# Strassen ring, `back`: when the first output block of each quad in a group is handed to its consumer

A Trainium2 kernel in Tile, reviewed for correctness before it was run.

## The reference

~~~python
import math
import jax, jax.numpy as jnp
from jax import lax
import numpy as np
D_MODEL = 1024
BATCH = 1
SEQ = 2048
DEPTH = 1
N_Q_HEADS = 16
N_KV_HEADS = 2
HEAD_DIM = 64
Q_GROUP = N_Q_HEADS // N_KV_HEADS
ATTN_WIDTH = N_Q_HEADS * HEAD_DIM
KV_WIDTH = N_KV_HEADS * HEAD_DIM
WINDOW = 128
BLOCK = 128
NEG_INF = -1e30
NUM_BUCKETS = 32
MAX_DISTANCE = 128
POOL_WINDOWS = (2, 4, 8, 16)
N_POOL_GROUPS = 4
POOL_WIDTH = D_MODEL
POOL_GROUP_WIDTH = POOL_WIDTH // N_POOL_GROUPS
DEEPNORM_ALPHA = (2 * DEPTH) ** 0.25
DEEPNORM_BETA = (8 * DEPTH) ** -0.25
LN_EPS = 1e-5
SPLITS = (ATTN_WIDTH, KV_WIDTH, KV_WIDTH, ATTN_WIDTH, POOL_WIDTH, POOL_WIDTH, D_MODEL, D_MODEL)
IN_WIDTH = sum(SPLITS)
kernel_name = "hybrid_swa_sink_pool_deepnorm_adaln"
def layer_norm(x, gain, bias):
    xf = x.astype(jnp.float32)
    mu = jnp.mean(xf, axis=-1, keepdims=True)
    var = jnp.mean(jnp.square(xf - mu), axis=-1, keepdims=True)
    y = (xf - mu) * lax.rsqrt(var + LN_EPS)
    return (y * gain.astype(jnp.float32) + bias.astype(jnp.float32)).astype(x.dtype)
def t5_causal_bucket(dist):
    max_exact = NUM_BUCKETS // 2
    is_small = dist < max_exact
    d = jnp.maximum(dist, 1).astype(jnp.float32)
    large = max_exact + (jnp.log(d / max_exact) / math.log(MAX_DISTANCE / max_exact)
                         * (NUM_BUCKETS - max_exact)).astype(jnp.int32)
    large = jnp.minimum(large, NUM_BUCKETS - 1)
    return jnp.where(is_small, dist, large)
def band_structure(n_blocks, rel_bias):
    q_loc = jnp.arange(BLOCK)[:, None]
    k_loc = jnp.arange(2 * BLOCK)[None, :]
    dist = q_loc + BLOCK - k_loc
    in_window = (dist >= 0) & (dist < WINDOW)
    key_exists = (jnp.arange(n_blocks)[:, None, None] > 0) | (k_loc[None] >= BLOCK)
    mask = in_window[None] & key_exists
    bucket = t5_causal_bucket(jnp.maximum(dist, 0))
    bias = rel_bias.astype(jnp.float32)[bucket]
    bias = jnp.transpose(bias, (2, 0, 1)).reshape(N_KV_HEADS, Q_GROUP, BLOCK, 2 * BLOCK)
    return mask, bias
def sliding_window_sink_attention(q, k, v, sinks, bias, mask):
    B, S, _ = q.shape
    nb = S // BLOCK
    qb = q.reshape(B, nb, BLOCK, N_KV_HEADS, Q_GROUP, HEAD_DIM)
    def band(t):
        t = t.reshape(B, S, N_KV_HEADS, HEAD_DIM)
        t = jnp.pad(t, ((0, 0), (BLOCK, 0), (0, 0), (0, 0)))
        t = t.reshape(B, nb + 1, BLOCK, N_KV_HEADS, HEAD_DIM)
        return jnp.concatenate([t[:, :-1], t[:, 1:]], axis=2)
    kb, vb = band(k), band(v)
    logits = jnp.einsum('bnqhgd,bnkhd->bnhgqk', qb, kb).astype(jnp.float32) * (HEAD_DIM ** -0.5) + bias
    logits = jnp.where(mask[None, :, None, None], logits, NEG_INF)
    sink = jnp.broadcast_to(sinks.astype(jnp.float32).reshape(N_KV_HEADS, Q_GROUP, 1, 1),
                            logits.shape[:-1] + (1,))
    probs = jax.nn.softmax(jnp.concatenate([logits, sink], axis=-1), axis=-1)[..., :-1]
    out = jnp.einsum('bnhgqk,bnkhd->bnqhgd', probs.astype(v.dtype), vb)
    return out.reshape(B, S, ATTN_WIDTH)
def multiscale_causal_pool(u):
    B, S, _ = u.shape
    ug = u.reshape(B, S, N_POOL_GROUPS, POOL_GROUP_WIDTH).astype(jnp.float32)
    cs = jnp.concatenate([jnp.zeros((B, 1, N_POOL_GROUPS, POOL_GROUP_WIDTH), jnp.float32),
                          jnp.cumsum(ug, axis=1)], axis=1)
    outs = []
    for gi, w in enumerate(POOL_WINDOWS):
        csg = cs[:, :, gi]
        lo = jnp.pad(csg, ((0, 0), (w - 1, 0), (0, 0)))[:, :S]
        count = jnp.minimum(jnp.arange(1, S + 1), w).astype(jnp.float32)[None, :, None]
        outs.append((csg[:, 1:] - lo) / count - ug[:, :, gi])
    return jnp.stack(outs, axis=2).astype(u.dtype)
def setup_inputs(seed: int = 0) -> dict:
    key = jax.random.key(seed)
    ks = jax.random.split(key, 16)
    f32 = jnp.float32
    n = lambda k, shape: jax.random.normal(k, shape, f32)
    return {
        "x": n(ks[0], (BATCH, SEQ, D_MODEL)),
        "c": n(ks[1], (BATCH, D_MODEL)),
        "rel_bias": 0.5 * n(ks[2], (NUM_BUCKETS, N_Q_HEADS)),
        "w_ada": 0.1 * D_MODEL ** -0.5 * n(ks[3], (DEPTH, D_MODEL, 3 * D_MODEL)),
        "b_ada": 0.01 * n(ks[4], (DEPTH, 3 * D_MODEL)),
        "w_in": D_MODEL ** -0.5 * n(ks[5], (DEPTH, D_MODEL, IN_WIDTH)),
        "sinks": n(ks[6], (DEPTH, N_Q_HEADS)),
        "w_pool_mix": POOL_GROUP_WIDTH ** -0.5 * n(ks[7], (DEPTH, N_POOL_GROUPS, POOL_GROUP_WIDTH, POOL_GROUP_WIDTH)),
        "pool_scale": 1.0 + 0.1 * n(ks[8], (DEPTH, POOL_WIDTH)),
        "w_attn_proj": DEEPNORM_BETA * ATTN_WIDTH ** -0.5 * n(ks[9], (DEPTH, ATTN_WIDTH, D_MODEL)),
        "w_pool_proj": DEEPNORM_BETA * POOL_WIDTH ** -0.5 * n(ks[10], (DEPTH, POOL_WIDTH, D_MODEL)),
        "w_out": DEEPNORM_BETA * D_MODEL ** -0.5 * n(ks[11], (DEPTH, D_MODEL, D_MODEL)),
        "ln_gain": 1.0 + 0.02 * n(ks[12], (DEPTH, D_MODEL)),
        "ln_bias": 0.02 * n(ks[13], (DEPTH, D_MODEL)),
    }
def reference(x, c, rel_bias, w_ada, b_ada, w_in, sinks, w_pool_mix, pool_scale,
              w_attn_proj, w_pool_proj, w_out, ln_gain, ln_bias):
    B, S, _ = x.shape
    mask, bias = band_structure(S // BLOCK, rel_bias)
    offsets = [int(o) for o in np.cumsum(SPLITS)[:-1]]
    for l in range(DEPTH):
        mod = jax.nn.silu(c) @ w_ada[l] + b_ada[l]
        shift, scale, gate = jnp.split(mod, 3, axis=-1)
        u = x * (1.0 + scale[:, None, :]) + shift[:, None, :]
        h = u @ w_in[l]
        q, k, v, a_gate, p_in, p_gate, m_a, m_p = jnp.split(h, offsets, axis=-1)
        a = sliding_window_sink_attention(q, k, v, sinks[l], bias, mask) * jax.nn.silu(a_gate)
        a = a @ w_attn_proj[l]
        p = jnp.einsum('bsgc,gcd->bsgd', multiscale_causal_pool(p_in), w_pool_mix[l]).reshape(B, S, POOL_WIDTH)
        p = (p * pool_scale[l]) * jax.nn.silu(p_gate)
        p = p @ w_pool_proj[l]
        y = jax.nn.sigmoid(m_a) * a + jax.nn.sigmoid(m_p) * p
        y = (y @ w_out[l]) * (1.0 + gate[:, None, :])
        x = layer_norm(DEEPNORM_ALPHA * x + y, ln_gain[l], ln_bias[l])
    return x
_drawn_inputs = setup_inputs
def setup_inputs(seed=0):
    import zlib
    import numpy as np
    out = dict(_drawn_inputs(seed))
    spreads = {}
    factors = {'c': 4.439,
     'rel_bias': 8.0,
     'w_ada': 4.447,
     'b_ada': 8.0,
     'sinks': 8.0,
     'pool_scale': 7.063,
     'w_attn_proj': 3.191,
     'ln_gain': 2.89,
     'ln_bias': 2.747}
    for name, (base, spread) in spreads.items():
        noise = np.random.default_rng([zlib.crc32(name.encode()), seed]).standard_normal(out[name].shape)
        drawn = base * np.exp(spread * noise) if base else spread * noise
        out[name] = __import__('jax').numpy.asarray(drawn.astype(out[name].dtype))
    for name, factor in factors.items():
        out[name] = (out[name] * factor).astype(out[name].dtype)
    return out
~~~

## The kernel before

This version passed the check below.

Parts that the change does not touch are left out, as marked.

~~~python
import math
from contextlib import ExitStack
from itertools import cycle
import numpy as np
import concourse.bass as bass
import concourse.tile as tile
from concourse import mybir
from concourse.masks import make_identity
from concourse._compat import with_exitstack
F32 = mybir.dt.float32
F32R = mybir.dt.float32r
AF = mybir.ActivationFunctionType
ALU = mybir.AluOpType
PSUM = bass.MemoryType.PSUM
DRAM = bass.MemoryType.DRAM
P = 128
D = 1024
S = 2048
KT = D // P
CH = 512
NCH = S // CH
NB = CH // P
HEADS = 16
HD = 64
WIN = 128
BUCKETS = 32
MAX_DIST = 128
BIG = 1.0e30
ALPHA = 2.0 ** 0.25
EPS = 1e-5
POOL_W = (2, 4, 8, 16)
ET = 384
TQ, TK, TV, TAG, TPG, TMA, TMP = 0, 8, 9, 10, 18, 26, 34
# ... lines 34 to 70 left out
):
    nc = tc.nc
    pe, act, dve, pool, sp = (Ordered(tc, e) for e in (nc.tensor, nc.scalar, nc.vector, nc.gpsimd, nc.sync))
    dp = ctx.enter_context(tc.tile_pool(name="dp", bufs=1, space=DRAM))
    cp = ctx.enter_context(tc.tile_pool(name="cp", bufs=1))
    ps = ctx.enter_context(tc.tile_pool(name="ps", bufs=1, space=PSUM))
    wp = ctx.enter_context(tc.tile_pool(name="wp", bufs=1))
    def set_tile(pl, n):
        return pl.tile([P, 4, 2, CH], F32R, tag=f"set_{n}", name=f"set_{n}")
    sets = {n: set_tile(cp, n) for n in ("B11", "T1", "B21")}
    ident = cp.tile([P, P], F32, name="ident")
    mod = cp.tile([P, 24], F32, name="mod")
    nsink = cp.tile([P, HEADS], F32, name="nsink")
    psc = cp.tile([P, KT], F32, name="psc")
    carry = cp.tile([P, KT, 16], F32, name="carry")
    fix = cp.tile([P, 4, 16], F32, name="fix")
    mhalf = cp.tile([P, 1], F32, name="mhalf")
    warm = cp.tile([P, 1], F32, name="warm")
    wmix_d = dp.tile([KT, P, 2, KT, P], F32, name="wmix_d")
    e_d = dp.tile([HEADS, ET], F32, name="e_d")
    e_rep = dp.tile([P, HEADS, ET], F32, name="e_rep")
    gate_d = dp.tile([KT, P], F32, name="gate_d")
    set_names = ("B11", "T1", "T2", "B21", "T3", "B22", "T4", "B12")
    def set_store(name):
        return {n: dp.tile([2, P, 2, CH], F32, name=f"{name}_{n}") for n in set_names}
    def split_store(name):
        return {n: dp.tile([4, P, 2, CH], F32, name=f"{name}_{n}_split") for n in set_names}
    b12_d = dp.tile([2, P, 2, CH], F32, name="b12_d")
    u1_d = split_store("u1")
    wo_d = split_store("wo")
    ain0_d = split_store("ain0")
    ain_d = [set_store(f"ain{s}") for s in range(2)]
    pin_d = [set_store(f"pin{s}") for s in range(2)]
    gates_d = {n: dp.tile([2, KT, 2, P, CH], F32, name=f"{n}_d") for n in ("ag", "pg", "ma", "mp")}
    y_d = dp.tile([S // P, P, KT, P], F32, name="y_d")
    def cols(t, n):
        return t[:, n * CH : (n + 1) * CH]
    def as32(ap):
        return ap.bitcast(F32)
    def low(engine, dst, src, hi):
        engine.tensor_tensor(dst, src, as32(hi), ALU.subtract)
    def mm(*args, **kw):
        pe.matmul(*args, **kw)
    def mm3(acc, whi, wlo, uhi, ulo, start, stop, **kw):
        mm(acc, whi, uhi, start=start, stop=False, **kw)
        mm(acc, whi, ulo, start=False, stop=False, **kw)
        mm(acc, wlo, uhi, start=False, stop=stop, **kw)
    def bank(tag="mm"):
        return ps.tile([P, CH], F32, tag=tag, bufs={"mm": 4, "lg": 2, "pt": 1, "pv": 1}[tag], name=tag)
    class Pools:
        def __init__(self, name, **bufs):
            self.name, self.bufs, self.turns = name, bufs, {}
        def __enter__(self):
            self.stack = ExitStack()
            self.t = self.stack.enter_context(tc.tile_pool(name=self.name, bufs=1, reuse_waits="tile"))
            return self
        def __exit__(self, *e):
            self.stack.close()
        def weights(self):
            return wp.tile([P, 4, CH], F32, tag="W", bufs=2, name="W")
        def last(self, own):
            return (self.t if own else wp).tile([P, CH], F32, tag="A22", bufs=2, name="A22")
        def split(self):
            return wp.tile([P, D], F32R, tag="wset", bufs=4, name="w_set")
        def turn_of(self, ring):
            return next(self.turns[ring]) if ring in self.turns else None
        def spare(self, dt=F32):
            room = self.turn_of("spare")
            if room is not None:
                return room
            return self.t.tile([P, D], dt, tag="spare", bufs=self.bufs["spare"], name="spare")
        def c(self, name="c", dt=F32, tag="c"):
            return self.t.tile([P, CH], dt, tag=tag, bufs=self.bufs[tag], name=name)
        def p(self, name):
            return self.c(name, tag="p")
    def split_set(name, i, src, n=1, eng=None):
        a, d = eng or (nc.scalar, nc.vector)
        t = sets[name]
        dst = t[:, i : i + n]
        hi, lo = dst[:, :, 0, :], dst[:, :, 1, :]
        if n == 1:
            hi, lo = t[:, i, 0, :], t[:, i, 1, :]
        a.copy(hi, src)
        low(d, lo, src, hi)
    def build(ph, name, half, src):
        r = ph.spare()
        nc.sync.dma_start(r, src[half].rearrange("p a b -> p (a b)"))
        split_set(name, 2 * half, r.rearrange("p (a b) -> p a b", a=2), 2)
    def fill_set(name, half, src, eng=None):
        dst = as32(sets[name][:, 2 * half : 2 * half + 2])
        (eng or nc.sync).dma_start(dst, src[2 * half : 2 * half + 2].rearrange("i p h c -> p i h c"))
    def put(q, store, name, i, src):
        q.dma_start(store[name][i // 2, :, i % 2, :], src)
    def kept_parts(ph, dst, src):
        t = []
        def split():
            at = ph.turn_of("parts")
            if at:
                t.extend(cols(rooms["k"], n + 2) for n in at)
            else:
                t.extend(ph.c(n, F32R) for n in ("k_hi", "k_lo"))
            act.copy(t[0], src())
            low(dve, t[1], src(), t[0])
        def keep():
            for h in range(2):
                sp.dma_start(dst[:, h, :], as32(t[h]))
        return split, keep
    def sums_to(ph, store, i, load, work, b12):
        b = []
        def x(r, c):
            return b[r][:, c * CH : (c + 1) * CH]
        def fetch():
            b.extend((ph.spare(), ph.spare()))
            b.reverse()
            for r in (1, 0):
                load(b[r], r)
        def sub(out, a, c):
            return lambda: pool.tensor_tensor(x(*out), x(*a), x(*c), ALU.subtract)
        todo = [(0, fetch), (3, lambda: work(b[0], 0)), (3.5, lambda: work(b[1], 1))]
        todo += [(at, sub(*z)) for at, z in (
            (7.5, ((0, 1), (0, 1), (0, 0))),
            (9, ((1, 1), (1, 1), (0, 1))),
            (10.5, ((1, 0), (1, 0), (1, 1))),
            (12, ((0, 0), (1, 1), (0, 0))),
        )]
        for at, name, z in (
            (4, "B11", (0, 0)), (4.7, "B12", (0, 1)), (5.4, "B21", (1, 0)), (6.1, "B22", (1, 1)),
            (8.5, "T1", (0, 1)), (10, "T2", (1, 1)), (11.5, "T4", (1, 0)), (13, "T3", (0, 0)),
        ):
            if b12 or name != "B12":
                split, keep = kept_parts(ph, store[name][i], lambda z=z: x(*z))
                todo += [(at, split), (at + 1, keep)]
        return sorted(todo, key=lambda t: t[0])
    def resplit(ph, name, half):
        r = []
        def fetch():
            r.append(ph.spare())
            sp.dma_start(r[0], ain_d[0][name][half].rearrange("p a b -> p (a b)"))
        todo = [(0, fetch)]
        for j in range(2):
            split, keep = kept_parts(ph, ain0_d[name][2 * half + j], lambda j=j: r[0][:, j * CH : (j + 1) * CH])
            todo += [(3 + j, split), (4 + j, keep)]
        return todo
    class Quad:
        def __init__(self, srcs, consume):
            self.srcs, self.consume = srcs, consume
        def load(self, ph, own, q=nc.sync, e=nc.gpsimd):
            self.w, self.a22 = ph.weights(), ph.last(own)
            x = self.w
            q.dma_start(x[:, 2, :], self.srcs[1][:, 0:CH])
            q.dma_start(self.a22, self.srcs[1][:, CH:])
            q.dma_start(x[:, 0::3, :], by_two(self.srcs[0]))
            if e is not None:
                self.sum1(e)
        def sum1(self, e):
            e.tensor_tensor(self.w[:, 1, :], self.w[:, 2, :], self.a22, ALU.add)
        def mid(self, e=nc.gpsimd):
            x = self.w
            e.tensor_tensor(x[:, 1, :], x[:, 1, :], x[:, 0, :], ALU.subtract)
            e.tensor_tensor(x[:, 2, :], x[:, 0, :], x[:, 2, :], ALU.subtract)
        def late(self, e=nc.gpsimd):
            x = self.w
            e.tensor_tensor(x[:, 3, :], x[:, 3, :], x[:, 1, :], ALU.subtract)
        def first(self):
            return self.w[:, 0:2]
        def second(self):
            return self.w[:, 1::2]
        def third(self):
            return self.w[:, 2:4]
    def halves(hi, lo):
        return [(hi[:, x * CH : (x + 1) * CH], lo[:, x * CH : (x + 1) * CH]) for x in range(2)]
    def by_two(t):
        return t.rearrange("p (a c) -> p a c", a=2)
    def pair_split(ph, raw, a=nc.scalar, d=nc.vector):
        hi, lo = ph.split(), ph.split()
        a.copy(by_two(hi), raw)
        low(d, by_two(lo), raw, by_two(hi))
        return halves(hi, lo)
    def half_split(ph, raw):
        s = ph.split()
        hi, lo = s[:, 0:CH], s[:, CH:]
        nc.scalar.copy(hi, raw)
        low(nc.vector, lo, raw, hi)
        return hi, lo
    def product(acc, w, name, first=False, i0=0, i1=4):
        t = sets[name]
        hi, lo = w
        for i in range(i0, i1):
            cols = slice(i * P, (i + 1) * P)
            mm3(
                acc,
                hi[:, cols],
                lo[:, cols],
                t[:, i, 0, :],
                t[:, i, 1, :],
                first and i == 0,
                i == 3,
                skip_group_check=True,
            )
    def front(ph, q, tick):
        w = pair_split(ph, q.first())
        q.mid()
        a, b = bank(), bank()
        product(a, w[0], "B11", True)
        tick()
        product(b, w[1], "T1", True)
        tick()
        return a, b, None, None
    def back(ph, grp, opened, nxt, own, tick, b22_first=False):
        st = []
        for q, (a, b, c, w, *copy) in zip(grp, opened):
            p5 = ph.p("p5")
            if w is None:
                c = bank("lg")
                nc.scalar.copy(c, a)
                nc.scalar.copy(p5, b)
                w = pair_split(ph, q.second())[::-1]
                q.late()
                product(c, w[1], "T2")
            else:
                u2 = copy[0] if copy else ph.p("u2")
                if not copy:
                    nc.scalar.copy(u2, a)
                if c is None:
                    c = bank("lg")
                    product(c, w[1], "T2", True)
                nc.vector.tensor_tensor(c, c, u2, ALU.add)
                nc.scalar.copy(p5, b)
            tick()
            nc.vector.tensor_tensor(b, c, p5, ALU.add)
            if not copy:
                product(a, w[0], "B21")
            tick()
            q.consume(ph, 0, 0, a)
            st.append((q, b, c, p5))
        w = {}
        def ask(q):
            defer(1, lambda: q.load(ph, own, sp if b22_first else nc.sync, None))
            defer(3, lambda: q.sum1(nc.gpsimd))
        def third(x):
            w[x] = pair_split(ph, st[x][0].third())[::-1]
            if x < len(nxt):
                ask(nxt[x])
        def with_t3(x):
            q, b, c, p5 = st[x]
            product(c, w[x][1], "T3")
            tick()
            nc.vector.tensor_tensor(p5, c, p5, ALU.add)
            q.consume(ph, 1, 1, p5)
        def with_b22(x):
            q, b, c, p5 = st[x]
            product(b, w[x][0], "B22")
            tick()
            q.consume(ph, 0, 1, b)
        if b22_first:
            for x in range(len(st)):
                third(x)
                with_b22(x)
            for x in range(len(st)):
                with_t3(x)
        else:
            for x in range(len(st)):
                third(x)
                with_t3(x)
                with_b22(x)
        for q in nxt[len(st) :]:
            ask(q)
        for q, b, c, p5 in st:
            w = half_split(ph, q.a22)
            product(c, w, "T4")
            tick()
            q.consume(ph, 1, 0, c)
    now, due = [0], []
    def defer(ticks, f):
        due.append((now[0] + ticks, len(due), f))
    def run_due(every=False):
        while due and (every or any(d[0] <= now[0] for d in due)):
            d = min(due, key=lambda d: d[:2])
            due.remove(d)
            d[2]()
    def ring(ph, groups, opened, hooks, nxt, after, b22_first=False):
        pos = [0, 0]
        def tick():
            for f in hooks.get((pos[0], pos[1]), ()):
                f()
            for f in hooks.get((pos[0] - len(groups), pos[1]), ()):
                f()
            pos[1] += 1
            now[0] += 1
            run_due()
        for gi, grp in enumerate(groups):
            pos[:] = [gi, 0]
            own = gi % 2 == 0 and gi + 1 < len(groups)
            back(ph, grp, opened, (groups + [nxt])[gi + 1], own, tick, b22_first and gi == 0)
            if gi + 1 < len(groups):
                opened = [front(ph, q, tick) for q in groups[gi + 1]]
        result = after(tick) if after else None
        if not (after and nxt):
            run_due(True)
        return result
    def steps(hooks, groups, start, todo):
        sizes = [5 * len(g) + 2 * len(n) for g, n in zip(groups, groups[1:] + [[]])]
        for offset, f in todo:
            gi, at = 0, int(start + offset)
            while at >= sizes[gi]:
                at -= sizes[gi]
                gi += 1
            hooks.setdefault((gi, at), []).append(f)
    PLAN = (
        (0, "B11", 0), (1, "B11", 1), (2, "T1", 0), (4, "T1", 1), (5, "T2", 0), (6, "T2", 1), (8, "B21", 0),
        (9, "B21", 1), (11, "T3", 0), (12, "T3", 1), (14, "B22", 0), (15, "B22", 1), (17, "T4", 0), (18, "T4", 1),
    )
    SPLIT_AT = (1, 2, 3, 4, 6, 7, 8, 9, 11, 12, 14, 15, 16, 17)
    def set_steps(ph, store):
        if store["B11"].shape[0] == 4:
            return [(p, lambda n=n, h=h: fill_set(n, h, store[n])) for p, n, h in PLAN]
        raw, todo = {}, []
        def fetch(k):
            name, half = PLAN[k][1:]
            raw[k] = ph.spare()
            sp.dma_start(raw[k], store[name][half].rearrange("p a b -> p (a b)"))
        def split(k):
            name, half = PLAN[k][1:]
            split_set(name, 2 * half, by_two(raw[k]), 2, (act, dve))
        for k, at in enumerate(SPLIT_AT):
            if k < 2:
                todo.append((0, lambda k=k: fetch(k)))
            todo.append((at, lambda k=k: split(k)))
            if k + 2 < len(SPLIT_AT):
                todo.append((at, lambda k=k: fetch(k + 2)))
        return todo
    def planned(hooks, ph, store, last, pending={}):
        if last:
            pending["steps"] = set_steps(ph, store)
        for p, f in pending["steps"]:
            if (p < 14) == last:
                hooks.setdefault((-1, p) if last else (0, p - 14), []).append(f)
        return hooks
    def kv_quad(s):
        vts = []
        def consume(ph, mi, t, src):
            if mi == 0:
                if s == 0 and t == 0:
                    place_kv(ph)
                take_k(s, t, src)
            else:
                vt = ph.c("vt")
                nc.scalar.copy(vt, src)
                vts.append((t, vt))
        def turn(i):
            if s > 0 and i == 0:
                nc.vector.tensor_copy(vv[:, 0], vv[:, 2 * NB])
            turn_v(*vts[i])
        return Quad((win[TK], win[TV]), consume), turn
    def gate_quad(s, name, base, m, kind):
        def consume(ph, mi, t, src):
            g = ph.c("sig")
            nc.scalar.activation(g, src, AF.Sigmoid)
            if kind == "silu":
                nc.vector.tensor_tensor(g, g, src, ALU.mult)
            elif kind == "scaled":
                nc.vector.scalar_tensor_tensor(g, src, psc[:, m + mi : m + mi + 1], g, ALU.mult, ALU.mult)
            defer(2, lambda: sp.dma_start(gates_d[name][s, m + mi, t], g))
        return Quad((win[base + m], win[base + m + 1]), consume)
    def wide(ph, i):
        return ph.t.tile([P, D], F32, tag=f"wide{i}", bufs=1, name=f"wide{i}")
    def attn_quad(s, m):
        def consume(ph, mi, t, src):
            k = m + mi
            g = ph.c("ga")
            nc.sync.dma_start(g, gates_d["ma"][s, k, t])
            if k not in ta:
                ta[k] = wide(ph, k)
            nc.vector.tensor_tensor(ta[k][:, t * CH : (t + 1) * CH], src, g, ALU.mult)
        return Quad((wap[m], wap[m + 1]), consume)
    def pool_quad(s, m):
        def consume(ph, mi, t, src):
            g = ph.c("gp")
            nc.sync.dma_start(g, gates_d["mp"][s, m + mi, t])
            nc.vector.tensor_tensor(g, src, g, ALU.mult)
            dst = ta[m + mi][:, t * CH : (t + 1) * CH]
            nc.gpsimd.tensor_tensor(dst, g, dst, ALU.add)
            k = 8 * s + 4 * t
            to = y_d[k : k + 4, :, m + mi, :].rearrange("s p q -> p s q")
            defer(3, lambda: sp.dma_start(to, dst.rearrange("p (s q) -> p s q", s=4)))
        return Quad((wpp[m], wpp[m + 1]), consume)
    zs = {}
    def load_z(ph, row):
        if row < S // P:
            zs[row] = [wide(ph, 2 + row % 6), 0]
            sp.dma_start(zs[row][0], xr[row * P : (row + 1) * P, :])
    def norm_row(ph, row, z):
        def small(name):
            return ph.t.tile([P, 1], F32, tag=name, bufs=2, name=name)
        total, mean, down, rs = (small(x) for x in ("total", "mean", "down", "rs"))
        def sums():
            act.activation(z, z, AF.Copy, accum_out=total)
        def squares():
            dve.tensor_scalar(mean, total, 1.0 / D, None, ALU.mult)
            dve.tensor_scalar(down, total, -1.0 / D, None, ALU.mult)
            act.activation(ph.spare(), z, AF.Square, bias=down, accum_out=rs)
        def power():
            dve.tensor_scalar(rs, rs, 1.0 / D, EPS, ALU.mult, ALU.add)
            pool.tensor_tensor(rs, rs, mhalf, ALU.pow)
            dve.scalar_tensor_tensor(z, z, mean, vec["gain"], ALU.subtract, ALU.mult)
        def scale():
            dve.scalar_tensor_tensor(z, z, rs, vec["lnb"], ALU.mult, ALU.add)
        def store():
            sp.dma_start(out[row * P : (row + 1) * P, :], z)
            defer(3, lambda: load_z(ph, row + 6))
        for at, f in ((1, sums), (2, squares), (3, power), (4, scale), (6, store)):
            defer(at, f)
    def last_stats(row, n, zn):
        nc.vector.bn_stats(carry[:, row - 12, 6 * n : 6 * n + 6], zn)
    def last_norm(row, z):
        st, mv, rs = (carry[:, row - 12, a:b] for a, b in ((0, 12), (12, 14), (14, 15)))
        nc.vector.bn_aggr(mv, st)
        nc.vector.tensor_scalar(rs, mv[:, 1:2], EPS, None, ALU.add)
        nc.gpsimd.tensor_tensor(rs, rs, mhalf, ALU.pow)
        nc.vector.scalar_tensor_tensor(z, z, mv[:, 0:1], vec["gain"], ALU.subtract, ALU.mult)
        for n, q in enumerate((nc.sync, nc.scalar)):
            zn = cols(z, n)
            nc.vector.scalar_tensor_tensor(zn, zn, rs, cols(vec["lnb"], n), ALU.mult, ALU.add)
            q.dma_start(out[row * P : (row + 1) * P, n * CH : (n + 1) * CH], zn)
    def out_quad(k):
        def consume(ph, mi, n, src):
            row = k + mi
            z, n_done = zs[row]
            zs[row][1] += 1
            zn = cols(z, n)
            nc.vector.scalar_tensor_tensor(zn, zn, ALPHA, src, ALU.mult, ALU.add)
            if row > 12:
                last_stats(row, n, zn)
            if n_done:
                if row > 12:
                    last_norm(row, z)
                else:
                    norm_row(ph, row, z)
        return Quad(tuple(y_d[k + i].rearrange("p k q -> p (k q)") for i in range(2)), consume)
    def turn_v(t, vt):
        vtp = bank(("pt", "pv")[t]).rearrange("p (b a d) -> p b a d", b=NB, a=2)
        for b in range(NB):
            pe.transpose(vtp[:, b].rearrange("p a d -> p (a d)"), vt[:, b * P : (b + 1) * P], ident)
        dst = vv[:, 1 + NB * t : 1 + NB * (t + 1)]
        nc.scalar.copy(dst[:, :, :, 0:HD], vtp)
        for kv in range(2):
            low(nc.vector, dst[:, :, kv, HD:], vtp[:, :, kv, :], dst[:, :, kv, 0:HD])
    def take_k(s, t, kp):
# ... lines 519 to 521 left out
        for kv in range(2):
            src = kp[kv * HD : kv * HD + HD, :]
            for half in (kv, 1 - kv):
                dst = kk[half * HD : half * HD + HD, kv, :, c0 : c0 + CH]
                nc.scalar.copy(dst[:, 0, :], src)
                low(nc.vector, dst[:, 1, :], src, kk[kv * HD : kv * HD + HD, kv, 0, c0 : c0 + CH])
    def bias_rows():
        room = cp.tile([P, 4 * D], F32, tag="set_T2", name="head_T2")
# ... lines 530 to 557 left out
    def first_q(ph, turn=None):
        raw, hi, lo = ph.spare(), ph.split(), ph.split()
        nc.sync.dma_start(raw, win[TQ])
        nc.scalar.copy(hi, raw)
        low(nc.vector, lo, raw, hi)
        accs = []
# ... lines 564 to 570 left out
    def attention(ph, s, q0, nxt):
# ... lines 572 to 574 left out
        def ld(name, src):
            x = tp.tile([P, CH], F32, tag="ld", bufs=3, name=name)
# ... lines 577 to 588 left out
        def take_q(acc):
            qs = tp.tile([P, 2, CH], F32R, tag="qs", bufs=3, name="qs")
# ... lines 591 to 599 left out
        def bias_tile(j):
            bt = tp.tile([P, 2, 2 * P], F32, tag="bt", bufs=2, name="bt")
# ... lines 602 to 604 left out
        def pool_sums(m, t, acc):
            g = m // 2
            w = POOL_W[g]
            vb = tp.tile([P, 16 + CH], F32, tag="vb", bufs=1, name="vb")
            act.copy(vb[:, 16:], acc)
            act.copy(vb[:, 0:16], carry[:, m, :])
            act.copy(carry[:, m, :], acc[:, CH - 16 :])
            cur, k = vb, 1
            while k < w:
                nx = tp.tile([P, 16 + CH], F32, tag="nxt", bufs=3, name="nxt")
# ... lines 615 to 663 left out
        def turn_mms(L, k0):
            pt = ps.tile([P, 2, 2, P], F32, tag="pt", bufs=1, name="pt")
# ... lines 666 to 680 left out
        N = KT * 2 * NB
        U = 2 * NB
        def stage(kind, half, t):
            return tp.tile([P, CH], F32, tag=f"{kind}{half}{t}", bufs=1, name=f"{kind}{half}{t}")
# ... lines 685 to 693 left out
        def early_hi(x, which):
            hi, lo = ph.split(), ph.split()
            pre[x, which] = hi, lo
            act.copy(by_two(hi), nxt_group[x].second() if which else nxt_group[x].first())
        def early_lo(x, which):
            hi, lo = pre[x, which]
# ... lines 700 to 717 left out
        for n in range(N + 5):
# ... lines 719 to 728 left out
            if n - 3 in pvs:
                pv = pvs.pop(n - 3)
                jj, tt, bb = (n - 3) // U, (n - 3) // NB % 2, (n - 3) % NB
                if bb == 0:
                    outs[jj, tt] = tp.tile([P, CH], F32, tag="o", bufs=2, name="o")
                if bb == 1:
                    ags[jj, tt] = ld("ag", gates_d["ag"][s, jj, tt])
                o2 = tp.tile([HD, 2, P], F32, tag="o2", bufs=2, name="o2")
                act.copy(o2, pv[HD:])
                for h in range(2):
                    dve.tensor_tensor(
# ... lines 740 to 744 left out
            if pt is not None:
                h0 = k0 // P
                pth = tp.tile([P, 2, 2, P], F32R, tag="pth", bufs=1, name="pth")
                ptl = tp.tile([P, 2, 2, P], F32R, tag="ptl", bufs=1, name="ptl")
                act.copy(pth[:, h0:], pt[:, h0:])
            if n < N:
                lg, c0 = lgs.pop(n)
                L = tp.tile([P, 2, 260], F32, tag="L", bufs=3, name="L")
                nm = tp.tile([P, 2], F32, tag="nm", bufs=4, name="nm")
                sm = tp.tile([P, 2], F32, tag="sm", bufs=4, name="sm")
                act.copy(L[:, :, 256], nsink[:, 2 * j : 2 * j + 2])
                for h in range(2):
                    dve.tensor_tensor_reduce(
# ... lines 758 to 794 left out
            if w in tiles and tiles[w][0] is not None:
                raw, hi, lo = tiles[w]
                if n % 4 == 1:
                    act.copy(by_two(hi), raw)
                if n % 4 == 2:
                    low(pool, by_two(lo), raw, by_two(hi))
# ... lines 801 to 805 left out
            for what in puts:
                put(pool if n >= 64 else sp, *what)
            puts.clear()
            for at, x, which in ((57, 0, 0), (60, 1, 0), (62, 0, 1), (64, 1, 1)):
                if n == at:
# ... lines 811 to 815 left out
            if n == 64:
                opened[0].append(nxt_group[0].w[:, 0, :])
                act.copy(opened[0][4], opened[0][0])
            for st in range(2):
                if n % U == 3 + 2 * st and (j, st) in sums:
# ... lines 821 to 849 left out
    def fold_parts(ph, g):
# ... lines 851 to 857 left out
        def split(half):
            if half == 0:
                for n in ("mhi", "mlo"):
                    m.append(wp.tile([P, CH], F32R, tag="A22", bufs=2, name=n))
                act.copy(m[0], r[0])
                low(dve, m[1], r[0], m[0])
            w[:] = (cols2(rooms["k"], n) for n in range(2))
            act.copy(w[0], r[1 + half])
            low(dve, w[1], r[1 + half], w[0])
        accs = []
# ... lines 868 to 878 left out
        def keep():
            for k, acc in accs:
                src = acc.rearrange("p e (m d) -> p e m d", m=2)
                st = [ph.c(n, F32R).rearrange("p (m e d) -> p m e d", m=2, e=2) for n in ("st_hi", "st_lo")]
                by = [x.rearrange("p m e d -> p e m d") for x in st]
                act.copy(by[0], src)
                low(dve, by[1], src, by[0])
                for hl in range(2):
                    dst = wmix_d[2 * g : 2 * g + 2, :, hl, k : k + 2, :].rearrange("m p k d -> p m k d")
                    pool.dma_start(dst, as32(st[hl]))
            accs.clear()
        return (
            (0, lambda: fetch(0)),
# ... lines 892 to 918 left out
    def head(ph):
        ct = ph.t.tile([P, KT], F32, tag="ct", bufs=1, name="ct")
        sg = ph.t.tile([P, KT], F32, tag="sg", bufs=1, name="sg")
        cb = ph.t.tile([P, D], F32, tag="cb", bufs=1, name="cb")
        big = kvp.tile([P, 4 * (P + 2 * CH)], F32, tag="kk", name="head_kk")
        small = kvp.tile([P, 2 * (2 * NB + 1) * P], F32, tag="vv", name="head_vv")
        early = [pl.tile([P, 4 * D], F32, tag=f"set_{n}", name=f"head_{n}") for n, pl in (("B22", cp), ("T3", ph.t), ("T4", ph.t))]
# ... lines 926 to 1014 left out
        def second_pair(x):
            o, u2 = opened[x], ph.p("u2")
            o[2:] = bank("lg"), pair_split(ph, grp[x].second(), act, dve)[::-1], u2
            act.copy(u2, o[0])
        def more(x, name, i0, i1):
            a, b, c, w, _ = opened[x]
# ... lines 1021 to 1095 left out
    def second_phase(ph, opened, groups, turn):
# ... lines 1097 to 1099 left out
        cb = ph.t.tile([P, D], F32, tag="cb", bufs=1, name="cb")
# ... lines 1101 to 1129 left out
    def place_kv(ph):
        nonlocal kk, vv
        ph.turns.clear()
        kk = kvp.tile([P, 2, 2, P + 2 * CH], F32R, tag="kk", name="kk")
        vv = kvp.tile([P, 2 * NB + 1, 2, P], F32R, tag="vv", name="vv")
# ... lines 1135 to 1137 left out
    kvp = kv_stack.enter_context(tc.tile_pool(name="kvp", bufs=1))
# ... lines 1139 to 1141 left out
    with Pools("g0", spare=2, p=2, c=5) as ph:
        started = head(ph)
        rooms["k"] = kvp.tile([P, 4 * (P + 2 * CH)], F32R, tag="kk", name="room_k")
        rooms["v"] = kvp.tile([P, 2 * (2 * NB + 1) * P], F32, tag="vv", name="room_v")
# ... lines 1146 to 1159 left out
    with Pools("mix", spare=2, p=2, c=5) as ph:
# ... lines 1161 to 1169 left out
        for i, (groups, store) in enumerate(phases):
# ... lines 1171 to 1184 left out
            if i in (2, 4):
                ta.clear()
            if i == 3:
                def vectors():
# ... lines 1189 to 1194 left out
_INS = ['xt', 'xr', 'c', 'ccol', 'relT', 'wadat', 'wada', 'bada', 'win', 'wpt', 'sinks', 'mix', 'pscale', 'wap', 'wpp', 'wout', 'gain', 'lnb']
_OUT = (S, D)
def kernel(**inputs):
# ... lines 1198 to 1229 left out
    for name in _INS:
        v = np.ascontiguousarray(laid[name])
        arrays[f"in_{name}_dram"] = v
        args.append(nc.dram_tensor(f"in_{name}_dram", v.shape, mybir.dt.from_np(v.dtype), kind="ExternalInput").ap())
    args.append(nc.dram_tensor("out_0_dram", _OUT, F32, kind="ExternalOutput").ap())
# ... lines 1235 to 1239 left out
~~~

## The change

The change regroups the evacuation of the first output block in `back`. A quad that arrives with its partial sum already copied out and its B21 product already done no longer has its block consumed at once. The block is held, and the held blocks are consumed together after the next quad that ran its own B21 product. This keeps consumer work on the scalar, vector and DMA queues out of the way of the opening T2 and B21 work of the group.

~~~diff
--- before.py
+++ after.py
@@ -277,8 +277,9 @@
         tick()
         return a, b, None, None
     def back(ph, grp, opened, nxt, own, tick, b22_first=False):
         st = []
+        held = []
         for q, (a, b, c, w, *copy) in zip(grp, opened):
             p5 = ph.p("p5")
             if w is None:
                 c = bank("lg")
@@ -300,10 +301,15 @@
             nc.vector.tensor_tensor(b, c, p5, ALU.add)
             if not copy:
                 product(a, w[0], "B21")
             tick()
-            q.consume(ph, 0, 0, a)
             st.append((q, b, c, p5))
+            held.append((q, a))
+            if copy:
+                continue
+            for q, a in held:
+                q.consume(ph, 0, 0, a)
+            held.clear()
         w = {}
         def ask(q):
             defer(1, lambda: q.load(ph, own, sp if b22_first else nc.sync, None))
             defer(3, lambda: q.sum1(nc.gpsimd))
~~~

## The check

The check is the build for the chip, then a run in the instruction-level simulator with its race detector on. The run must end, and the outputs must be finite and agree with the reference within bounds. The ways it can end:

A. it passes
B. a data race: two accesses to the same memory (SBUF, PSUM or DRAM) that nothing orders, a PSUM bank conflict among them
C. a semaphore race: a wait that different increments can meet, or an increment or clear that is not ordered with a wait and can change what the wait sees
D. deadlock or hang: instructions wait on each other for ever, whether the build finds the cycle, the simulator stops, or the run times out
E. NaN or inf turns up in an output or on the way
F. wrong values: finite, but they differ from the reference by more than the check allows
G. a read of memory that was never written or still holds another tile's data, or an access out of bounds
H. the build refuses the kernel: no space, an operand or instruction that the hardware rules do not allow, or a check of the builder such as low-precision accumulation
I. the chip stops the program with an error

## The review, before the run

**What the edit does.** Each pass of the loop appends `(q, a)` to `held`. `if copy: continue` skips the flush, and any other quad runs `for q, a in held: q.consume(ph, 0, 0, a)` and clears the list. No flush follows the loop. A block is therefore consumed only if its own quad, or a later quad of the same group, has an empty `copy`. `held` is local, so a leftover entry is lost when `back` returns.

**Shapes of `opened`, case by case.**

1. `front` returns `a, b, None, None`. `copy` is empty, so the flush runs on each pass as before. Safe.

2. Attention. `opened[0].append(nxt_group[0].w[:, 0, :])` gives a copy to entry 0 only, as far as the shown lines go. Quad 0 is held for two ticks, and quad 1 flushes both in the old order. Safe.

3. Head. `second_pair(x)` runs `o[2:] = bank("lg"), pair_split(...)[::-1], u2`, so the entry becomes five long and `copy` is `[u2]`. `more(x, ...)` unpacks `a, b, c, w, _ = opened[x]`, which also requires five. Both take `x` and index `opened[x]`, so they are written for every quad of the group.
   - The budgets fit two quads: `p=2` holds two `u2`, "lg" has 2 banks, "mm" has 4, and `wset` has 4 for two hi/lo pairs.
   - With both entries copied, `continue` is taken on both trips. `held` ends with 2 entries and 0 consumes. A one-quad group would lose its block in the same way.

**What the lost call does.** The first group of the head should be gate quads. The kv quad returns `turn`, which `first_q(ph, turn)` takes, and its `place_kv` ends the use of `rooms`, so it belongs late in the ring. For a gate quad, `consume(ph, 0, 0, a)` is the only writer of `gates_d[name][s, m + mi, t]` at s=0, mi=0, t=0. Two blocks of [128, 512] would never be stored. The other three blocks of each quad still arrive through `with_t3`, `with_b22` and the T4 loop.

Every gate block is read later. Examples are `ld("ag", gates_d["ag"][s, jj, tt])` in attention and `nc.sync.dma_start(g, gates_d["ma"][s, k, t])` in `attn_quad`. With no write to those bytes, the DMA has no producer to wait for and fetches never-written DRAM, which the simulator holds as NaN. Unless a check stops the read first, the multiply by the gate would carry that into the output.

If the kv quad were in that group instead, `place_kv` would be skipped. `take_k` at t=1 would then index a `kk` that had not been placed, and the build would stop.

**Checked and found safe.**
- Rebinding `q, a` in the inner loop: nothing below it in that pass uses them, and `st` already holds the tuple.
- PSUM banks: `a` stays live longer, but a0, b0, a1 and b1 already occupy the four "mm" banks until later in `back`. The next `front` asks for banks only after `back` returns. An unread `a` can still be released.
- `p` slots: in the attention case p5_0, u2_1 and p5_1 share 2 slots. u2_1 is read by the `c` add before p5_1 is written, as before.
- `w[:, 0, :]` used as `u2`: `second()` reads rows 1 and 3 and `third()` reads rows 2 and 3. The delay does not touch it.
- Order of `c` and `wide` tiles: quad 0 still precedes quad 1.
- Deferred stores: `defer(2, ...)` counts from the later tick and still runs.
- Races: Tile derives the dependencies from the moved calls.
- Numerics: no arithmetic changes for a block that is consumed.

**Least trusted place.** `if copy: continue` with no flush after the loop, for the group opened by `head`. The lines of `head` that call `second_pair` are not shown. Only a two-quad group whose second entry lacks a copy would pass. The remaining doubt is whether the tool reports an unwritten read or a NaN.

A 0.10, B 0.01, C 0.01, D 0.03, E 0.23, F 0.06, G 0.48, H 0.07, I 0.01

Forecast: G

## The result

The version produced NaN or inf.

~~~text
NonfiniteError: ag_d_138 has 65536 nan elements, 100%
~~~

## The repair

A later version passed the same check. Against the failing version:

~~~diff
--- before.py
+++ after.py
@@ -298,19 +298,19 @@
                 nc.vector.tensor_tensor(c, c, u2, ALU.add)
                 nc.scalar.copy(p5, b)
             tick()
             nc.vector.tensor_tensor(b, c, p5, ALU.add)
             if not copy:
                 product(a, w[0], "B21")
             tick()
             st.append((q, b, c, p5))
             held.append((q, a))
-            if copy:
+            if b22_first and copy:
                 continue
             for q, a in held:
                 q.consume(ph, 0, 0, a)
             held.clear()
         w = {}
         def ask(q):
             defer(1, lambda: q.load(ph, own, sp if b22_first else nc.sync, None))
             defer(3, lambda: q.sum1(nc.gpsimd))
         def third(x):
~~~

## Why

The fault is in how `back` drains `held`. Each trip appends `(q, a)`. Then `if copy: continue` skips the flush, and nothing flushes after the loop. `held` is local to `back`, so an entry is consumed only if its own quad, or a later quad of the same group, has an empty `copy`.

In the lines shown, `copy` is filled in two places. Attention appends one element, to `opened[0]` only, so a later quad without a copy can drain the list. In `head`, `second_pair(x)` replaces everything from `o[2:]` with a bank, a weight pair and `u2`, so entry `x` has five elements and `copy` is `[u2]`. `more(x, ...)` unpacks five names as well. If every quad of the group that `head` opens has been through `second_pair`, no trip reaches the flush. With two quads, `held` ends with two entries and no call of `q.consume(ph, 0, 0, a)`. The bank `a` holds a finished sum, but nobody reads it.

For a gate quad that call is the only way to `sp.dma_start(gates_d[name][s, m + mi, t], g)` with `mi` = 0 and `t` = 0. The block therefore keeps the NaN that the simulator puts in unwritten memory.

The message fits in name and in size. It names `ag_d`, whose tile is `[2, KT, 2, P, CH]`, or 2 × 8 × 2 = 32 blocks of 128 × 512 = 65536 elements. The report of 65536 elements at 100% is one whole block out of 32. Attention reads exactly that unit in `ld("ag", gates_d["ag"][s, jj, tt])`.

The repair is the single line `if b22_first and copy:`. It changes behaviour only for a quad that has a copy while `b22_first` is false. Such a quad now drains `held` on its own trip, as in the version that passed. Since the repaired version passes, the lost block came from a group of that kind. That points to the group opened by `head`, because attention's copy is the only other one shown. The line restores the missing store; it does not silence a check.

The repair keeps the delay for `b22_first` groups, which still rely on a last quad without a copy. Moving the flush after the loop as an unconditional drain would remove that reliance too (not run). The append to `held`, the inner `for` and `held.clear()` are as they were and are sound. The rebinding of `q, a` there does no harm.

The evidence does not settle which index of `ag_d` was read or how many blocks were lost. The calls of `second_pair` and the calls of `ring` that set `b22_first` are in lines left out. That the failing group was the one from `head` is inferred from the code and the repair.

## On a chip

Yes: by the code, no instruction stores that gate block, so attention would multiply by whatever the DRAM held, and the output would be wrong, unless those bytes happened to hold the right block, with nothing in the program to notice. What unwritten DRAM holds on a chip is not stated by any page or run shown, so NaN in particular is a matter of the simulator's fill.

## The review in hindsight

The review named the cause. The deciding step was "With both entries copied, `continue` is taken on both trips. `held` ends with 2 entries and 0 consumes." It then followed the missing call to `gates_d` and to `ld("ag", gates_d["ag"][s, jj, tt])`, the tensor that the tool named.

It chose the wrong letter. It wrote that the DMA "fetches never-written DRAM, which the simulator holds as NaN", then gave G 0.48 and E 0.23, leaving open "whether the tool reports an unwritten read or a NaN". Its own sentence leaned towards E. The simulator fills unwritten memory with NaN. `gates_d` is made of separately named tiles in the pool `dp`, each allocated once, and other blocks of `ag_d` are written. In this run the first thing to show was the NaN in the data read.

## What to carry to other kernels

When work is moved from a loop body into a list that is drained later, list the shapes of input that reach the loop and check that each leaves the list empty at the exit. A `continue` in front of the only drain needs either a drain after the loop or a proof that the last element never takes it. To forecast the symptom, follow the lost call to its store: a DRAM block with no writer showed up in this run as NaN at a reader.
